# A change to a kernel

A Trainium2 kernel in raw Bass. Each change is traced through the code before it is run; then its result is given, and at the end why.

## The inputs

From the reference program:

~~~python
D_MODEL = 2048
BATCH = 1
SEQ = 256
DEPTH = 2
GRID_W = 64
CTX_LEN = 256
HD = 64
H_A = 8
D_A = H_A * HD
H_B = 12
HKV_B = 4
D_B = H_B * HD
KV_B = HKV_B * HD
H_C = 6
NOPE_C = 128
ROPE_DIM = 64
QK_C = NOPE_C + ROPE_DIM
V_C = 128
D_C = H_C * V_C
Q_LORA = 768
KV_LORA = 512
D_MIX = D_A + D_B + D_C
N_IN = 3 * D_A + D_B + 2 * KV_B + Q_LORA + KV_LORA + ROPE_DIM + D_MIX
NA_ROWS = 8
NA_COLS = 16
SW_WINDOW = 128
SW_BLOCK = 128
Q_BLOCK = 128
ROPE_BASE = 10000.0
ADA_SCALE = 0.5
EPS = 1e-6
NEG_INF = -1e30
DEPTH_2 = 1
N_META = 16
POOL_WIDTH = D_MODEL
POOL_WINDOWS = (2, 4, 8, 16)
N_POOL_GROUPS = len(POOL_WINDOWS)
POOL_GROUP = POOL_WIDTH // N_POOL_GROUPS
CONV_WIDTH = D_MODEL
CONV_K = 3
N_BRANCHES = 2
FFN_HIDDEN = ((8 * D_MODEL // 3 + 255) // 256) * 256
IN_PROJ_WIDTH = POOL_WIDTH + 3 * CONV_WIDTH + N_BRANCHES * D_MODEL
_drawn_inputs = setup_inputs
def setup_inputs(seed=0):
    out = dict(first_inputs(seed))
    for name, value in second_inputs(seed + 1).items():
        if name != "x":
            out[name + "_2"] = value
    return out
def setup_inputs(seed=0):
    import zlib
    import numpy as np
    out = dict(_drawn_inputs(seed))
    spreads = {}
    factors = {'norm_w': 8.0,
     'b_ada': 8.0,
     'qn_a': 8.0,
     'kn_a': 8.0,
     'rpb_a': 8.0,
     'qn_b': 8.0,
     'kn_b': 8.0,
     'sink_b': 8.0,
     'qa_norm': 8.0,
     'kva_norm': 8.0,
     'w_qb': 3.327,
     'qn_c': 8.0,
     'kn_c': 8.0,
     'norm_mix_g_2': 2.993,
     'b_gate_2': 8.0,
     'pool_scale_2': 47.021,
     'norm_ffn_g_2': 20.173,
     'norm_final_g_2': 7.772}
    for name, (base, spread) in spreads.items():
        noise = np.random.default_rng([zlib.crc32(name.encode()), seed]).standard_normal(out[name].shape)
        drawn = base * np.exp(spread * noise) if base else spread * noise
        out[name] = __import__('jax').numpy.asarray(drawn.astype(out[name].dtype))
    for name, factor in factors.items():
        out[name] = (out[name] * factor).astype(out[name].dtype)
    return out
~~~

## The kernel

This version passes the check below. Parts that the changes do not touch are left out, as marked.

~~~python
import concourse.bass as bass
import numpy as np
from concourse import mybir
F32 = mybir.dt.float32
F32R = mybir.dt.float32r
ALU = mybir.AluOpType
ACT = mybir.ActivationFunctionType
AXX = mybir.AxisListType.X
P = 128
D = 2048
DT = D // P
L = 256
DEPTH = 2
HD = 64
H_A, H_B, H_C = 8, 12, 6
NOPE, ROPE = 128, 64
QK_C = NOPE + ROPE
Q_LORA, KV_LORA = 768, 512
GRID_W, NA_COLS, NA_ROWS = 64, 16, 8
SW = 128
META = 16
N2 = META + L
FFN = 5632
FT = FFN // P
WINDOWS = (2, 4, 8, 16)
EPS = 1e-6
NEG = -1e30
BIG = 3e38
CH = 1024
# ... lines 30 to 43 left out
    at, out = 0, {}
# ... lines 45 to 48 left out
CONST, NCONST = table([
    ("ident", P), ("fold", HD), ("band", 5 * P), ("cols", GRID_W), ("cos", 2 * HD), ("sin", 2 * HD), ("mean", 1), ("sum4", 2),
    ("eps", 1)])
PARAM, NPARAM = table([
# ... lines 53 to 59 stand in the diff
        self.sem, self.step, self.n, self.table = nc.alloc_semaphore(name), step, 0, {}
    def up(self, *keys):
        self.n += self.step
        for k in keys:
            self.table[k if isinstance(k, tuple) else (k,)] = self.n
        return self.sem, self.step
    def at(self, *key):
        return self.sem, self.table[key] if Sig.known else 0
    def last(self):
        return self.sem, self.n
class Quiet:
    def then_inc(self, sem, step):
        return self
    def wait_ge(self, sem, n):
        return self
# ... lines 75 to 78 left out
class Group:
    def __init__(self, kind, layer, index, kt, width, cols, n, x, pieces, source, ready=None):
        self.kind, self.layer, self.index, self.kt, self.width, self.cols = kind, layer, index, kt, width, cols
        self.n, self.x, self.pieces, self.source, self.ready = n, x, pieces, source, ready
        self.kpc = CH // width
        self.nch = -(-kt // self.kpc)
        self.base = self.before = self.after = self.id = None
X_KINDS = ("ckv", "cq0", "cq1", "kvb", "qb", "ka", "qa", "va", "wqb", "wkvb")
# ... lines 87 to 100 left out
    for kind, cols, tt in (("ckv", cols_of(ckv, 512), tk), ("cq0", cols_of(cq, 512), tq),
                           ("cq1", cols_of(cq + 512, 256) + hb[8:], tq),
                           ("kvb", cols_of(kb, 256) + cols_of(vb, 256), tk), ("qb", hb[:8], tq),
                           ("ka", cols_of(ka, 512), tk), ("qa", cols_of(qa, 512), tq),
                           ("va", cols_of(va, 512), tk)):
# ... lines 106 to 116 left out
def tail_groups():
    def span(a):
        return [(a, a + 512)]
    mix, ffn = [], []
# ... lines 121 to 129 left out
    for j in range(4):
        mix.append(Group("ga", None, j, DT, 512, span(4 * D + 512 * j), L, "latent", 4, "w_in_2"))
        mix.append(Group("gbr", None, j, DT, 512, span(5 * D + 512 * j), L, "latent", 1, "w_in_2"))
        mix.append(Group("mix", None, j, DT, 512, span(512 * j), L, "conv", 4, "conv_out_w_2",
                         "conv" if j == 0 else None))
    for j in range(4):
        mix.append(Group("wo", None, j, DT, 512, span(512 * j), L, "mixed", 4, "w_o_2", "mixed" if j == 0 else None))
    for g in range(FT // 2):
# ... lines 138 to 144 stand in the diff
        self.kind, self.tile = UNITS[unit]
        self.layer, self.s, self.unit, self.stream, self.qt = layer, s, unit, stream, qt
        self.nk = 256 if stream else 512
        self.k0 = 256 if stream else 0
        self.q0 = 256 * stream + P * qt
# ... lines 150 to 157 left out
class Plan:
# ... lines 159 to 161 left out
        self.queue, self.at, self.left = [], 0, {}
    def add(self, *step):
        self.steps.append(step)
# ... lines 165 to 177 left out
    def gemm(self, groups):
        for _ in self.chunks(groups):
            pass
    def chunks(self, groups, made_before=0):
        for g in groups:
            g.base = 4 * self.turn
            self.turn ^= 1
            g.before, self.owner[g.base] = self.owner[g.base], g
        for g, after in zip(groups, groups[1:] + [None]):
            g.after, g.starts = None, True
            done = 0
            waiting, self.pending = self.pending, []
            made = made_before if g is groups[0] else 0
            for c in range(g.nch):
                if g.ready in ("h", "hn_mix", "hn_ffn", "cq", "y"):
                    upto = min(g.kt, 2 * c + 4)
                    for k in range(made, upto):
                        self.add("make", g, k)
                    made = upto
                if g.kind == "wqb" and (g.index == 1 or g.index == 2 and c == 0):
                    self.add("make_kv", g.layer, 3 * (g.index - 1) + c)
                while len(self.splits) < g.m0 + c + 1 + LEAD and self.at < len(self.queue):
                    self.split()
                if c == g.nch - 1 and after is not None and done == len(waiting):
                    g.after = after
                self.add("chunk", g, c)
                if g.kind in ("wout", "wo", "down") and g.index == 2 and c == 0:
                    self.add("sqrt_table")
                upto = -(-(c + 1) * len(waiting) // g.nch)
                for p in waiting[done:upto]:
                    self.add("evac", *p)
                done = upto
                yield c
            self.pending = [(g, p) for p in range(g.pieces)]
        for g in groups:
            if g.after is not None:
                g.after.starts = False
# ... lines 215 to 221 left out
def make_plan():
    pl = Plan()
    every = []
    layers = [layer_groups(l) for l in range(DEPTH)]
    mix, ffn = tail_groups()
# ... lines 227 to 240 left out
    for _ in range(LEAD):
# ... lines 242 to 247 left out
        for _ in range(n):
# ... lines 249 to 253 left out
    for l, (first, second, third) in enumerate(layers):
# ... lines 255 to 259 left out
        pl.add("barrier", ("gemm", l))
        pl.left[l] = pl.owner
        pl.turn, pl.owner = 0, {0: None, 4: None}
# ... lines 263 to 274 left out
        chunks = pl.chunks(third, 3)
# ... lines 276 to 279 left out
        for _ in chunks:
            pass
        pl.flush()
    pl.add("tail")
# ... lines 284 to 290 stand in the diff
def build(nc, d):
    pl = make_plan()
    S = {}
    def sig(name, step=1):
        S[name] = Sig(nc, name, step)
        return S[name]
    raw_in = [sig(f"raw_in{i}", 16) for i in range(RAW)]
    hi, lo, used, ada_used = sig("hi"), sig("lo"), sig("used"), sig("ada_used")
    a_ev, v_ev, p_ev, e_ev = sig("a_ev"), sig("v_ev"), sig("p_ev"), sig("e_ev")
    scored, turned, valued = sig("scored"), sig("turned"), sig("valued")
    maxed, normed, v_copied, a_copied, exped = (sig(n) for n in ("maxed", "normed", "v_copied", "a_copied", "exped"))
    y_made = sig("y_made")
    param_in, const_in, x_in, meta_in, rope_in = (
        sig(n, 16) for n in ("param_in", "const_in", "x_in", "meta_in", "rope_in"))
    xo_in = {a: sig(f"xo_in{a}", 16) for a in (0, 6, 12)}
# ... lines 306 to 312 stand in the diff
    place = [(nc.sbuf_base + 63) // 64 * 64]
    def region(nbytes):
        at = place[0]
# ... lines 316 to 318 left out
    def sb(name, shape, dt, at):
        return nc.alloc_sbuf_tensor_at("sb_" + name, list(shape), dt, offset=at)
    def own(name, shape, dt=F32):
        return sb(name, shape, dt, region(4 * int(np.prod(shape[1:]))))
    const = own("const", [P, NCONST])
    param = own("param", [P, NPARAM])
# ... lines 325 to 330 left out
    ssq = own("ssq", [P, 8, 8])
    rq = own("rq", [P, 4, 4])
    sk = own("sk", [P, 4])
    rope = own("rope", [P, 4, 2, 2 * HD])
# ... lines 335 to 338 left out
    TB = 2048
    block = region(16 * TB * 2 + 32 * TB + 1024 + 12 * TB)
    HB = 16 * TB
# ... lines 342 to 345 left out
    bias = [sb(f"bias{t}", [P, 9, 256], F32, block + HB + 3 * TB + t * 9 * 1024) for t in range(2)]
    t_at = block + 2 * HB
    T = sb("T", [P, 32, 512], F32, t_at)
# ... lines 349 to 354 left out
    SC = sb("scr", [P, 12, 512], F32, s_at)
# ... lines 356 to 369 left out
    hn_at = block + 2 * FT * N2 * 4
    NH = sb("hn_hi", [P, DT, N2], F32R, hn_at)
    NL = sb("hn_lo", [P, DT, N2], F32R, hn_at + NB)
    t3_at = hn_at + 2 * NB
    res_at = block + 153600 - NB
    assert t3_at + 4 * N2 * 4 <= res_at and block + 5 * NB + 4 * (N2 + 2) * 4 <= hn_at
# ... lines 376 to 383 stand in the diff
        a, b = CONST[name]
        return const[0:rows, a:b]
    def Pm(name, i, n=1):
        a = PARAM[name][0] + i
        return param[:, a:a + n]
    ident = C("ident")
# ... lines 390 to 440 left out
    ada_opens = {8: 0, 20: 1}
    def ada_bank(g):
# ... lines 443 to 449 stand in the diff
                "kvb": (T_KB, Pm("kn_b", l))}
    heads_at = {"qa": (0, 8), "ka": (0, 8), "qb": (0, 8), "cq1": (256, 4), "kvb": (0, 4)}
    rope_kind = {"qb": 0, "cq1": 0, "kvb": 1}
    def squares_of(tag):
        if tag == "x":
            return SC[:, 5, :], [SC[:, 6, :], SC[:, 7, :]], 512, 5, DT
        if tag == 0:
# ... lines 457 to 465 stand in the diff
        return RES[:, k, :] if tag == 1 else RES[:, k, META:]
    def token_tiles(n):
        return [(t, a, min(P, n - a)) for t, a in enumerate(range(0, n, P))]
    def sync_engine(SP):
        SP.dma_start(param[:, :], d["param"]).then_inc(*param_in.up("in"))
        for n, what in enumerate(pl.loads):
            s = n % RAW
            if n >= RAW:
                was = pl.loads[n - RAW]
                if was[0] == "ada":
                    SP.wait_ge(*ada_used.at(was[1], was[2]))
                else:
                    SP.wait_ge(*lo.at(was[0].id, was[1]))
            width = CH
            if what[0] != "ada":
                g, c = what
# ... lines 482 to 489 stand in the diff
        def ada_chunk(g, c, n):
            PE.wait_ge(*raw_in[n % RAW].at(n))
# ... lines 492 to 509 left out
        def mean(tag, buf, first, last, *keys):
            n, bank = squares_of(tag)[2:4]
            for t, a, w in token_tiles(n):
                mm = PE.matmul(PS[0:w, bank, t:t + 1], buf[:, a:a + w], C("mean"), start=first and t == 0, stop=last,
                               skip_group_check=True)
            mm.then_inc(*e_ev.up(*keys))
        def rstd_rows(tag):
            n, bank = squares_of(tag)[2:4]
            PE.wait_ge(*v_ev.at("recip", tag))
            for t, a, w in token_tiles(n):
                mm = PE.matmul(PS[:, bank, a:a + w], ssq[0:w, 0, t:t + 1].to_broadcast([w, P]), ident[0:w, 0:w],
                               start=True, stop=True)
            mm.then_inc(*e_ev.up(("rows", tag)))
        def ready(g, k):
# ... lines 524 to 537 left out
            elif g.ready == "ffn":
                PE.wait_ge(*v_ev.at("ffn", k))
        def banks_left(g):
            for e in drains[g.kind]:
                PE.wait_ge(*{"a": a_ev, "v": v_ev, "p": p_ev}[e].at("free", g.id))
# ... lines 543 to 545 left out
        def chunk(g, c):
            m = g.m0 + c
            s = m % RING
            PE.wait_ge(*lo.at(g.id, c))
# ... lines 550 to 554 left out
            for j, k in enumerate(ks):
                ready(g, k)
                if k == g.kt - 1 and g.after is not None:
# ... lines 558 to 564 stand in the diff
                        xt = slice(P * t, P * t + P)
# ... lines 566 to 571 stand in the diff
                        w = slice(w0 + t * P, w0 + t * P + P)
                        if g.kind == "kpe":
                            PE.matmul(o, whi[:, s, w], xh, start=k == 0, stop=False)
                            mm = PE.matmul(o, whi[:, s, w], xl, start=False, stop=k == g.kt - 1)
                            continue
                        PE.matmul(o, whi[:, s, w], xh, start=k == 0, stop=False)
# ... lines 578 to 583 stand in the diff
                if p == 0:
                    PE.wait_ge(*a_ev.at("kpt", l))
                    for t in range(4):
                        mm = PE.matmul(PS[:, g.base, t * P:t * P + HD], SC[:, 7, t * P:(t + 1) * P], C("fold"), start=True,
                                       stop=True)
                    mm.then_inc(*e_ev.up(("kpt", l)))
            elif g.kind in X_KINDS and g.kind != "va":
# ... lines 591 to 601 left out
                if g.kind in ("wqb", "wkvb"):
                    step = QK_C if g.kind == "wqb" else P
                    for h in range(2):
                        PE.transpose(PS[:, b, h * P:h * P + P], q[:, step * h:step * h + P], ident)
                    mm = PE.transpose(PS[:, b, 2 * P:3 * P], r[:, 0:P], ident)
                else:
# ... lines 608 to 615 stand in the diff
                    PE.wait_ge(*p_ev.at("sq", tag, npool - 1))
                    PE.wait_ge(*v_ev.at("free", before_last(g).id))
                    mean(tag, acc, True, False, ("msq", tag, -1))
                if k >= npool:
                    PE.wait_ge(*a_ev.at("sq", tag, k))
# ... lines 621 to 623 left out
        def attention_left(l, half):
            slots = slots_of(l)
            last = len(slots) - 1
            if half == 0:
                PE.wait_ge(*maxed.at(l, last, 1))
            else:
                PE.wait_ge(*v_copied.at(l, last))
                PE.wait_ge(*a_copied.at(l, last))
                PE.wait_ge(*y_made.at(l, slots[last].unit, slots[last].stream))
                PE.wait_ge(*v_ev.at("ada", 19 if l == 0 else 23))
        def score(l, slots, s):
# ... lines 635 to 644 left out
            if t.kind == "C":
                for h in range(2):
                    head = 2 * t.tile + h
                    PE.matmul(out[h], T[:, T_QN + head, qs], key_nope(head)[:, ks], start=True, stop=True,
                              skip_group_check=True)
# ... lines 650 to 692 left out
        for st in pl.steps:
# ... lines 694 to 705 left out
            elif st[0] == "mean":
                PE.wait_ge(*p_ev.at("sq", "x", DT - 1))
                PE.wait_ge(*const_in.at("in"))
                mean("x", squares_of("x")[0], True, True, ("msq", "x", DT - 1))
            elif st[0] == "layer":
                rstd_rows("x" if st[1] == 0 else 0)
                if st[1] == 0:
                    PE.wait_ge(*v_ev.at("ada", ADA_FIRST - 1))
                    PE.wait_ge(*v_ev.at("rstd", "x"))
                else:
                    PE.wait_ge(*v_ev.at("rstd", 0))
            elif st[0] in ("tail", "ffn"):
# ... lines 718 to 725 stand in the diff
    def o_prior(t):
        if t.stream:
# ... lines 728 to 741 left out
    def scalar_engine(AC):
        def split(m):
# ... lines 744 to 750 left out
            if m >= RING:
                was = pl.splits[m - RING]
                AC.wait_ge(*used.at(was[0].id, was[1]))
# ... lines 754 to 759 left out
        def square(tag, k):
            acc, bufs, n, _, npool = squares_of(tag)
            src = square_source(tag, k)
            if k == 0:
                AC.activation(acc[:, 0:n], src, ACT.Square).then_inc(*a_ev.up(("sq", tag, 0)))
                return
            if k >= 3:
                if k - 2 < npool:
                    AC.wait_ge(*p_ev.at("sq", tag, k - 2))
                else:
                    AC.wait_ge(*e_ev.at("msq", tag, k - 2))
            AC.activation(bufs[k % 2][:, 0:n], src, ACT.Square).then_inc(*a_ev.up(("sq", tag, k)))
        def root(tag):
            n, bank = squares_of(tag)[2:4]
            AC.wait_ge(*e_ev.at("msq", tag, DT - 1))
            full, rest = n // P, n % P
            ins = AC.activation(ssq[:, 0, 0:full], PS[:, bank, 0:full], ACT.Sqrt, bias=C("eps"))
            if rest:
                ins = AC.activation(ssq[0:rest, 0, full:full + 1], PS[0:rest, bank, full:full + 1], ACT.Sqrt,
                                    bias=C("eps", rest))
            ins.then_inc(*a_ev.up(("root", tag)))
        def make_h(l, k):
# ... lines 782 to 789 left out
            AC.wait_ge(*a_ev.last())
            if k == 0 and l:
                AC.wait_ge(*used.at("done", layer_last[l - 1].id))
            AC.activation(HH[:, k, :], SC[:, 3 + i, :], ACT.Copy).then_inc(*a_ev.up(("h", l, k)))
        def make_hn(tag, k):
            n = N2 if tag == "hn_mix" else L
            AC.wait_ge(*v_ev.at("xs", tag, k))
            AC.activation(NH[:, k, 0:n], T2[:, 4 + k % 2, 0:n], ACT.Copy).then_inc(*a_ev.up((tag, k)))
        def evac(g, p):
            l, gid = g.layer, g.id
            if p == 0:
                AC.wait_ge(*used.at("done", gid))
            if g.kind == "z":
# ... lines 803 to 805 left out
                AC.activation(SC[:, 8 + p, 0:g.n], PS[:, g.base + p, 0:g.n], ACT.Silu).then_inc(
# ... lines 807 to 809 left out
            elif g.kind == "va":
                if p < 4:
                    AC.activation(VA[:, p, :], PS[:, g.base + p, :], ACT.Copy).then_inc(
# ... lines 813 to 825 stand in the diff
                    AC.wait_ge(*v_ev.at("zeroed"))
                if k >= 2:
                    AC.wait_ge(*v_ev.at("pooled", k - 2))
                AC.activation(T2[:, 4 * (p % 2), 16 + N2 - g.n:16 + N2], PS[:, g.base + p, 0:g.n], ACT.Copy).then_inc(
                    *a_ev.up(("u", k), *([("free", gid)] if p == 3 else [])))
                AC.wait_ge(*v_ev.at("pool_sum", k))
                AC.activation(PH[:, k, 0:L], T2[:, 4 * (p % 2) + 3, 0:L], ACT.Copy).then_inc(*a_ev.up(("pooled", k)))
            elif g.kind == "gc":
# ... lines 834 to 837 left out
                ins.then_inc(*a_ev.up(("gc", g.index), ("free", gid)))
            elif g.kind == "gb":
                k = 4 * g.index + p
                AC.wait_ge(*v_ev.at("conv_y", k))
                AC.activation(CHI[:, k, 0:L], T3[:, p % 2, 0:L], ACT.Copy).then_inc(*a_ev.up(("conv", k)))
            elif g.kind == "ga":
# ... lines 844 to 846 left out
                AC.activation(T3[:, 2 + p % 2, 0:L], PS[:, g.base + p, 0:L], ACT.Sigmoid,
                              bias=Pm("b_gate", k)).then_inc(
                    *a_ev.up(("ga", k), *([("free", gid)] if p == 3 else [])))
            elif g.kind == "gbr":
                if g.index:
                    AC.wait_ge(*v_ev.at("mix_read", g.index - 1))
                for m in range(4):
                    ins = AC.activation(G4[:, m, 0:L], PS[:, g.base + m, 0:L], ACT.Sigmoid,
                                        bias=Pm("b_gate", DT + 4 * g.index + m))
# ... lines 856 to 870 left out
        def kpe(g, p):
# ... lines 872 to 878 left out
            AC.activation(SC[:, 5, 256 + t * HD:256 + (t + 1) * HD], PS[:, g.base, t * P:t * P + HD], ACT.Square,
                          accum_out=sk[:, t:t + 1]).then_inc(
                *a_ev.up(("sk", l, t), *([("free", g.id)] if t == 3 else [])))
        squared = {}
        def heads(g, p):
            l, nt = g.layer, g.n // P
            if p < nt:
                t = p
                key = (g.id, t)
                sq = SC[:, t % 2, :]
# ... lines 889 to 922 left out
            if t >= 0:
# ... lines 924 to 927 left out
                free = [("free", g.id)] if t == nt - 1 else []
# ... lines 929 to 993 left out
        def att(l, slots, s):
            if 2 <= s < len(slots) + 2:
# ... lines 996 to 998 left out
                if prior is not None:
                    AC.wait_ge(*valued.at(l, prior, t.stream))
                AC.activation(pt_of(t, 1)[:, :, P * t.qt:P * t.qt + P],
                              PS[:, 5, 0:t.nk].rearrange("p (a b) -> p a b", b=P), ACT.Copy).then_inc(
                    *a_copied.up((l, s - 2)))
        for st in pl.steps:
# ... lines 1005 to 1018 left out
            elif st[0] == "layer":
                root("x" if st[1] == 0 else 0)
            elif st[0] == "tail":
                root(1)
# ... lines 1023 to 1029 stand in the diff
                    make_h(g.layer, k)
                elif g.ready == "cq":
                    make_cq(g.layer, k)
# ... lines 1033 to 1061 left out
    def vector_engine(VE):
# ... lines 1063 to 1085 left out
        def rstd(tag, dst):
            n, bank = squares_of(tag)[2:4]
            VE.wait_ge(*a_ev.at("root", tag))
            full, rest = n // P, n % P
            ins = VE.reciprocal(ssq[:, 0, 0:full], ssq[:, 0, 0:full])
            if rest:
                ins = VE.reciprocal(ssq[0:rest, 0, full:full + 1], ssq[0:rest, 0, full:full + 1])
            ins.then_inc(*v_ev.up(("recip", tag)))
            VE.wait_ge(*e_ev.at("rows", tag))
            VE.tensor_copy(dst[:, 0:n], PS[:, bank, 0:n]).then_inc(*v_ev.up(("rstd", tag)))
            VE.wait_ge(*v_ev.last())
# ... lines 1097 to 1103 left out
        def scaled(l, k):
# ... lines 1105 to 1111 left out
        def make_h(l, k):
            if k == 0:
                scaled(l, 0)
            if k + 1 < DT:
                scaled(l, k + 1)
# ... lines 1117 to 1124 stand in the diff
                VE.wait_ge(*v_ev.at(tag, k - 2))
            VE.scalar_tensor_tensor(T2[:, 4 + k % 2, 0:n], RES[:, k, N2 - n:], Pm(wname, k), T2[:, 1, 0:n], ALU.mult,
# ... lines 1127 to 1136 left out
        def evac(g, p):
            l, gid = g.layer, g.id
            if p == 0:
                VE.wait_ge(*used.at("done", gid))
            if g.kind in X_KINDS and g.kind != "va":
                heads(g, p)
            elif g.kind == "wout":
# ... lines 1144 to 1146 left out
                for t in range(1 if l else 2):
                    c = slice(256 * t, 256 * t + 256)
                    o = RES[:, k, META:] if l else T[:, k, c]
# ... lines 1150 to 1162 stand in the diff
                if k == 0:
                    VE.wait_ge(*v_ev.at("hn_mix", DT - 1))
                    for j in range(8):
                        ins = VE.memset(T2[:, j, 0:16], 0.0)
# ... lines 1167 to 1169 left out
                while step < w_:
                    dst = base + 1 + (src - base) % 2
                    a, b = 16 + N2 - g.n + 2 * step - 1, 16 + N2
                    VE.tensor_tensor(T2[:, dst, a:b], T2[:, src, a:b], T2[:, src, a - step:b - step], ALU.add).then_inc(
                        *v_ev.up())
                    VE.wait_ge(*v_ev.last())
                    src, step = dst, step * 2
                VE.scalar_tensor_tensor(T2[:, base + 3, 0:L], T2[:, src, 16 + META:16 + N2], 1.0 / w_,
                                        T2[:, base, 16 + META:16 + N2], ALU.mult, ALU.subtract).then_inc(
                    *v_ev.up(("pool_sum", k)))
                VE.wait_ge(*a_ev.at("pooled", k))
                VE.tensor_tensor(PL[:, k, 0:L], T2[:, base + 3, 0:L], PH[:, k, 0:L].bitcast(F32), ALU.subtract).then_inc(
                    *v_ev.up(("pooled", k)))
            elif g.kind == "ya":
                for m in range(4):
                    k = 4 * g.index + m
                    ins = VE.tensor_scalar(YA[:, k, 0:L], PS[:, g.base + m, 0:L], Pm("pool_scale", k), None, ALU.mult)
                ins.then_inc(*v_ev.up(("ya", g.index), ("free", gid)))
# ... lines 1188 to 1199 left out
                VE.tensor_scalar(Y, CV[:, p, META - 2:N2 - 2], Pm("conv_w", k), None, ALU.mult).then_inc(*v_ev.up())
                for tap in (1, 2):
                    VE.wait_ge(*v_ev.last())
                    VE.scalar_tensor_tensor(Y, CV[:, p, META - 2 + tap:N2 - 2 + tap], Pm("conv_w", DT * tap + k), Y,
                                            ALU.mult, ALU.add).then_inc(*v_ev.up())
# ... lines 1205 to 1238 left out
                VE.tensor_tensor(FL[:, f, 0:L], Y, FH[:, f, 0:L].bitcast(F32), ALU.subtract).then_inc(*v_ev.up(("ffn", f)))
        def heads(g, p):
            l, nt = g.layer, g.n // P
            if p < nt:
                t = p
                key = (g.id, t)
                sq, q, r = SC[:, t % 2, :], SC[:, 2 + t % 3, :], SC[:, 5 + t % 2, :]
# ... lines 1246 to 1327 left out
            if t >= 0:
                key = (g.id, t)
                free = [("free", g.id)] if t == nt - 1 else []
# ... lines 1331 to 1411 left out
        for st in pl.steps:
# ... lines 1413 to 1450 left out
            elif st[0] == "rq":
                VE.tensor_tensor(rq[:, :, 0], rq[:, :, 0], rq[:, :, 1], ALU.add).then_inc(*v_ev.up(("rq_sum", st[1])))
# ... lines 1453 to 1467 stand in the diff
            layer_last[g.layer] = g
    def pool_engine(PO):
        def square(tag, k):
            acc, bufs, n, _, npool = squares_of(tag)
            if 1 <= k < npool:
                PO.wait_ge(*a_ev.at("sq", tag, k))
                if k > 1:
                    PO.wait_ge(*p_ev.last())
                PO.tensor_tensor(acc[:, 0:n], acc[:, 0:n], bufs[k % 2][:, 0:n], ALU.add).then_inc(*p_ev.up(("sq", tag, k)))
        def load_rope(l):
            PO.dma_start(rope[:, :, :, :].rearrange("p a b c -> p (a b c)"), d["rope"][l]).then_inc(*rope_in.up(l))
        def make_rope(l):
            PO.wait_ge(*rope_in.at(l))
            for j, name in enumerate(("cos", "sin")):
                v = rope[:, :, j, :]
                PO.tensor_tensor(v, v, C(name).unsqueeze(1).to_broadcast([P, 4, 2 * HD]), ALU.mult).then_inc(*p_ev.up())
            PO.wait_ge(*p_ev.last())
            for kind, scale in ((0, HD ** -0.5), (2, QK_C ** -0.5)):
                v = rope[:, kind, :, :]
                PO.tensor_scalar(v, v, float(scale), None, ALU.mult).then_inc(*p_ev.up(("rope", l)))
            PO.wait_ge(*p_ev.last())
        def swap(dst, src, n, kind, t, *keys):
            w_ = rope[:, kind, 1, t * HD:(t + 1) * HD].rearrange("p (b c) -> p b c", c=32)
            PO.wait_ge(*p_ev.last())
# ... lines 1492 to 1539 left out
        def load_x(l, a, b):
            n, src = (L, d["x1"]) if l else (2 * L, d["x"])
            PO.dma_start(T[:, 16 + a:16 + b, 0:n], src[:, a:b, 0:n]).then_inc(*xo_in[a].up(l))
        def load_bias(l, t):
            PO.dma_start(bias[t][:, 0:8, :].rearrange("p a b -> p (a b)"), d["bias"][l, t]).then_inc(*bias_in[t].up(l))
            PO.memset(bias[t][:, 8, :], 0.0).then_inc(*p_ev.up())
        def mask_bias(l, t):
            PO.wait_ge(*bias_in[t].at(l))
            v = bias[t][:, 0:8, :].rearrange("p a (b c) -> p (a b) c", c=GRID_W)
            PO.tensor_tensor(v, v, C("cols").unsqueeze(1).to_broadcast([P, 4 * H_A, GRID_W]), ALU.add).then_inc(
                *p_ev.up(("bias", l, t)))
        for st in pl.steps:
            if st[0] == "start":
                PO.memset(cond[:, :, :], 0.0).then_inc(*p_ev.up(("cond0",)))
                PO.dma_start(const[:, :], d["const"]).then_inc(*const_in.up("in"))
                PO.dma_start(T[:, 0:16, :], d["x"]).then_inc(*x_in.up("in"))
# ... lines 1556 to 1560 left out
            elif st[0] == "evac":
# ... lines 1562 to 1564 left out
                    PO.wait_ge(*a_ev.at("z", g.layer, i))
                    PO.dma_start(d["z"][i][:, 0:g.n], SC[:, 8 + p, 0:g.n]).then_inc(*z_out[p].up((g.layer, g.index)))
                elif g.kind == "kpe":
# ... lines 1568 to 1575 stand in the diff
                for i in range(2):
                    load_z(l, i)
                for t in range(2):
# ... lines 1579 to 1588 left out
            elif st[0] == "attended":
                l, slots = st[1:]
                last = slots[-1]
                PO.wait_ge(*valued.at(l, last.unit, last.stream))
# ... lines 1593 to 1599 left out
                else:
                    PO.wait_ge(*y_made.at(l, last.unit, last.stream))
                    PO.dma_start(RES[:, :, 0:META], d["meta"]).then_inc(*meta_in.up("in"))
# ... lines 1603 to 1619 left out
def constants():
    c = np.zeros((P, NCONST), np.float32)
    def put(name, v):
        a, b = CONST[name]
        c[:v.shape[0], a:b] = v
    i = np.arange(P)
    put("ident", np.eye(P, dtype=np.float32))
    put("fold", np.tile(np.eye(HD, dtype=np.float32), (2, 1)))
    q = np.arange(L)
    band = np.where(np.abs(q[:, None] - q[None, :]) <= SW, 0.0, NEG).astype(np.float32)
    b = np.zeros((P, 5 * P), np.float32)
    b[:, 0:P] = band[P:, :P]
    b[:, 2 * P:3 * P] = band[:P, P:]
    put("band", b)
    qc = i % GRID_W
    start = np.clip(qc - NA_COLS // 2, 0, GRID_W - NA_COLS)[:, None]
    kc = np.arange(GRID_W)[None, :]
    put("cols", np.where((kc >= start) & (kc < start + NA_COLS), 0.0, NEG).astype(np.float32))
    t = np.arange(L)
    nf = ROPE // 4
    inv = np.float32(10000.0) ** (-np.arange(nf, dtype=np.float32) / np.float32(nf))
    ar = (t // GRID_W).astype(np.float32)[:, None] * inv
    ac = (t % GRID_W).astype(np.float32)[:, None] * inv
    ang = np.concatenate([ar, ar, ac, ac], axis=-1)
    sign = np.where(np.arange(HD) // 16 % 2 == 0, -1.0, 1.0).astype(np.float32)
    put("cos", np.cos(ang).astype(np.float32).reshape(2, P, HD).transpose(1, 0, 2).reshape(P, 2 * HD))
    put("sin", (np.sin(ang).astype(np.float32) * sign).reshape(2, P, HD).transpose(1, 0, 2).reshape(P, 2 * HD))
    put("mean", np.full((P, 1), 1 / D, np.float32))
    sum4 = np.zeros((P, 2), np.float32)
    for s in range(2):
        sum4[s::32, s] = 1
    put("sum4", sum4)
    put("eps", np.full((P, 1), EPS, np.float32))
    return c
def pack(inputs):
    f = {k: np.asarray(v) for k, v in inputs.items()}
    loads = make_plan().loads
    stream = np.zeros((len(loads), P, CH), np.float32)
# ... lines 1658 to 1660 left out
    for n, what in enumerate(loads):
        if what[0] == "ada":
            g, c = what[1:]
            w = f["w_ada"][g // 12]
            k0, nk, cols, width = 2 * c, 2, [(g % 12 * 512, g % 12 * 512 + 512)], 512
        else:
# ... lines 1667 to 1672 left out
            k0, nk, cols, width = c * g.kpc, min(g.kpc, g.kt - c * g.kpc), g.cols, g.width
        blk = w[k0 * P:(k0 + nk) * P].reshape(nk, P, -1)
        dst = stream[n, :, :nk * width].reshape(P, nk, width)
        at = 0
# ... lines 1677 to 1679 left out
    par = np.zeros((P, NPARAM), np.float32)
    def put(name, v):
        a, b = PARAM[name]
        par[:, a:b] = v
    def cols(v):
        return v.reshape(-1, P).T
    put("b_ada", cols(f["b_ada"]))
    put("norm_w", cols(f["norm_w"]))
    for n in ("qn_a", "kn_a", "qn_b", "kn_b"):
        put(n, np.tile(f[n].T, (2, 1)))
    put("qa_norm", cols(f["qa_norm"]))
    put("kva_norm", cols(f["kva_norm"]))
    for n in ("qn", "kn"):
        put(n + "_n", f[n + "_c"][:, :NOPE].T)
        put(n + "_r", np.tile(f[n + "_c"][:, NOPE:].T, (2, 1)))
    put("sink", np.broadcast_to(f["sink_b"][:, B_ORDER].reshape(1, -1), (P, 2 * H_B)))
    cond = np.stack([f["c"][0], f["c_ctx"]], axis=-1).reshape(DT, P, 2)
    put("cond", cond.transpose(1, 0, 2).reshape(P, -1))
    put("norm_mix", cols(f["norm_mix_g_2"]))
    put("b_gate", cols(f["b_gate_2"]))
# ... lines 1700 to 1706 stand in the diff
    metaT = tokens(f["meta_tokens_2"])
    pad = np.zeros((DEPTH, H_A, 2 * NA_ROWS - 1, 2 * GRID_W - 1), np.float32)
    pad[..., GRID_W - NA_COLS:GRID_W + NA_COLS - 1] = f["rpb_a"]
    bias = np.zeros((DEPTH, 2, 2, GRID_W, H_A, 4, GRID_W), np.float32)
# ... lines 1711 to 1716 left out
    bias = bias.reshape(DEPTH, 2, P, H_A * 256)
    swap = [j + 16 if j % 32 < 16 else j - 16 for j in range(HD)]
    rope = np.zeros((DEPTH, P, 4, 2, 2, HD), np.float32)
    for j, w in enumerate((f["qn_b"], f["kn_b"], f["qn_c"][:, NOPE:], f["kn_c"][:, NOPE:])):
# ... lines 1721 to 1732 stand in the diff
    from concourse.bass_utils import run_bass_kernel_spmd
    nc = bacc.Bacc("TRN2", target_bir_lowering=False, num_devices=1)
    arrays = pack(inputs)
# ... lines 1736 to 1739 stand in the diff
~~~

## The check

Each version is built for the chip and then run in the instruction-level simulator with its race detector on. The run must end, and the outputs must be finite and agree with the reference within bounds. A version can fail by a data race, a semaphore race, a deadlock, NaN or inf, wrong values, a read of memory that it has not written, or a refusal by the build. The simulator fills memory that was never written with NaN and refuses most reads of bytes that still belong to an earlier tile. The race detector takes semaphore waits and drains, with what follows from them, as order. Queue order serves between TensorE's matmuls and transposes, except in the row-tile case below; on another engine it does not order a compute instruction's write after an earlier compute instruction's read, whatever the distance. It also counts as data races, when nothing orders them, two engines on one PSUM bank and 32-partition quadrant, reads included; two matmuls from different row tiles of one tiling mode into one bank and quadrant; and two Pool instructions in which different Q7 cores both read or both write the same 16 partitions, the cores being counted from each operand's start partition. A wait on an engine's compute instruction covers its earlier compute instructions. Most reads of SBUF or PSUM bytes last written under another tensor's name are refused, padding included.

## Change 1, to the kernel above

~~~diff
--- before.py
+++ after.py
@@ -53,7 +53,7 @@
     ("b_ada", 2 * 48), ("norm_w", 2 * DT), ("qn_a", 2), ("kn_a", 2), ("qn_b", 2), ("kn_b", 2),
     ("qa_norm", 2 * 6), ("kva_norm", 2 * 4), ("qn_n", 2), ("qn_r", 2), ("kn_n", 2), ("kn_r", 2),
     ("sink", 2 * H_B), ("cond", 2 * DT), ("norm_mix", DT), ("b_gate", 2 * DT),
-    ("pool_scale", DT), ("conv_w", 3 * DT), ("norm_ffn", DT), ("norm_final", DT)])
+    ("pool_scale", DT), ("conv_w", 3 * DT), ("norm_ffn", DT)])
 class Sig:
     known = False
     def __init__(self, nc, name, step=1):
@@ -138,7 +138,7 @@
         ffn.append(Group("ffn", None, g, DT, 512, [(256 * g, 256 * g + 256), (FFN + 256 * g, FFN + 256 * g + 256)], L,
                          "hn", 2, "w_gate_up_2", "hn_ffn" if g == 0 else None))
     for j in range(4):
-        ffn.append(Group("down", None, j, FT, 512, span(512 * j), L, "ffn", 4, "w_down_2", "ffn" if j == 0 else None))
+        ffn.append(Group("down", None, j, FT, 512, span(512 * j), L, "ffn", 1, "w_down_2", "ffn" if j == 0 else None))
     return mix, ffn
 class Slot:
     def __init__(self, layer, s, unit, stream, qt, streams):
@@ -284,7 +284,10 @@
     pl.gemm(mix)
     pl.flush()
     pl.add("ffn")
-    pl.gemm(ffn)
+    chunks = pl.chunks(ffn)
+    for n, _ in enumerate(chunks):
+        if n == 8 * (FT // 2):
+            pl.add("gain", ffn[FT // 2 - 1])
     pl.flush()
     pl.add("final")
     return pl
@@ -306,7 +309,7 @@
     bias_in = [sig(f"bias_in{t}", 16) for t in range(2)]
     z_out = [sig(f"z_out{m}", 16) for m in range(4)]
     z_in = [sig(f"z_in{m}", 16) for m in range(2)]
-    x_out = sig("x_out", 16)
+    x_out, gain_in = sig("x_out", 16), sig("gain_in", 16)
     out_out = [sig(f"out_out{j}", 16) for j in range(4)]
     by_engine = {"PE": (used, ada_used, e_ev, scored, turned, valued), "AC": (hi, a_ev, a_copied, exped),
                  "VE": (lo, v_ev, maxed, normed, v_copied, y_made), "PO": (p_ev,)}
@@ -376,8 +379,9 @@
     RES = sb("res", [P, DT, N2], F32, res_at)
     T2 = sb("tmp2", [P, 8, N2 + 16], F32, block + 3 * NB)
     T3 = sb("tmp3", [P, 4, N2], F32, t3_at)
-    T4 = sb("tmp4", [P, 4, N2], F32, hn_at)
-    SCALED = sb("scaled", [P, DT, L], F32, hn_at + 4 * N2 * 4)
+    OUT = sb("result", [P, 2, D], F32, hn_at)
+    GAIN = sb("gain", [P, D], F32, hn_at + 8 * D)
+    SQ = sb("sq", [P, 512], F32, hn_at + 12 * D)
     CV = sb("cv", [P, 4, N2 + 2], F32, block + 5 * NB)
     PS = nc.alloc_psum_tensor("ps", [P, 8, 512], F32)
     def C(name, rows=P):
@@ -443,7 +447,7 @@
         return 6 + g % 2 if g < ADA_FIRST else 7
     drains = {"z": "a", "kpe": "a", "ckv": "av", "cq0": "av", "cq1": "av", "kvb": "av", "qb": "av", "ka": "av",
               "qa": "av", "va": "a", "wqb": "av", "wkvb": "av", "wout": "v", "u": "a", "gc": "a", "ya": "v", "v": "v",
-              "gb": "v", "ga": "a", "gbr": "a", "mix": "v", "wo": "v", "ffn": "av", "down": "v"}
+              "gb": "v", "ga": "a", "gbr": "a", "mix": "v", "wo": "v", "ffn": "av", "down": "av"}
     def norm_tiles(l):
         return {"qa": (T_QA, wq[:, 4 * l:4 * l + 1]), "ka": (T_KA, Pm("kn_a", l)),
                 "qb": (T_QB, wq[:, 4 * l + 1:4 * l + 2]), "cq1": (T_QB + 4, wq[:, 4 * l + 1:4 * l + 2]),
@@ -457,9 +461,7 @@
             return SC[:, 5, :], [SC[:, 6, :], SC[:, 7, :]], 512, 3, DT - 4
         if tag == 1:
             return T[:, 0, :], [T[:, 2, :], T[:, 3, :]], N2, 3, DT - 4
-        if tag == "wo":
-            return T2[:, 0, 0:N2], [T2[:, 2, 0:N2], T2[:, 3, 0:N2]], L, 3, DT - 4
-        return T4[:, 0, :], [T4[:, 2, :], T4[:, 3, :]], L, 3, DT - 4
+        return T2[:, 0, 0:N2], [T2[:, 2, 0:N2], T2[:, 3, 0:N2]], L, 3, DT - 4
     def square_source(tag, k):
         if tag == "x" or tag == 0:
             return T[:, k, :]
@@ -482,8 +484,9 @@
                 width = min(g.kpc, g.kt - c * g.kpc) * g.width
             SP.dma_start(raw[:, s, 0:width], d["stream"][n][:, 0:width]).then_inc(*raw_in[s].up(n))
         for j in range(4):
-            SP.wait_ge(*v_ev.at("final", j))
-            SP.dma_start(d["out"][:, 4 * j:4 * j + 4, :], SCALED[:, 4 * j:4 * j + 4, :]).then_inc(*out_out[j].up("out"))
+            t, part = j % 2, slice(1024 * (j // 2), 1024 * (j // 2) + 1024)
+            SP.wait_ge(*(a_ev if t else v_ev).at("final", t, j // 2))
+            SP.dma_start(d["out"][:, t, part], OUT[:, t, part]).then_inc(*out_out[j].up("out"))
         for j in range(4):
             SP.wait_ge(*out_out[j].at("out"))
     def tensor_engine(PE):
@@ -558,7 +561,7 @@
                     banks_free(g.after)
                 w0 = j * g.width
                 xh, xl = parts(g, k)
-                if g.kind in X_KINDS:
+                if g.kind in X_KINDS or g.kind == "down":
                     wh, wl = whi[:, s, w0:w0 + g.width], wlo[:, s, w0:w0 + g.width]
                     for t in range(g.n // P):
                         o = PS[:, g.base + t, 0:g.width]
@@ -566,6 +569,8 @@
                         PE.matmul(o, xh[:, xt], wh, start=k == 0, stop=False)
                         PE.matmul(o, xh[:, xt], wl, start=False, stop=False)
                         mm = PE.matmul(o, xl[:, xt], wh, start=False, stop=k == g.kt - 1)
+                    if g.kind == "down" and k == 0:
+                        residual(g)
                 else:
                     for t in range(g.width // P):
                         o = PS[:, g.base + t, 0:g.n]
@@ -578,6 +583,11 @@
                         PE.matmul(o, whi[:, s, w], xl, start=False, stop=False)
                         mm = PE.matmul(o, wlo[:, s, w], xh, start=False, stop=k == g.kt - 1)
             mm.then_inc(*used.up((g.id, c), *([("done", g.id)] if c == g.nch - 1 else [])))
+        def residual(g):
+            for t in range(2):
+                for i in range(4):
+                    PE.matmul(PS[:, g.base + t, i * P:i * P + P], RES[:, 4 * g.index + i, META + P * t:META + P * t + P],
+                              ident, start=False, stop=False, skip_group_check=True)
         def evac(g, p):
             l = g.layer
             if g.kind == "kpe":
@@ -608,8 +618,8 @@
                     for i in range(2 if g.kind == "kvb" else 4):
                         mm = PE.transpose(PS[:, b, i * P:i * P + P], q[:, i * P:i * P + P], ident)
                 mm.then_inc(*e_ev.up(("pb", *key)))
-            elif g.kind in ("wout", "wo", "down"):
-                tag = {"wout": l, "wo": "wo", "down": "down"}[g.kind]
+            elif g.kind in ("wout", "wo"):
+                tag = {"wout": l, "wo": "wo"}[g.kind]
                 k = 4 * g.index + p
                 acc, bufs, _, bank, npool = squares_of(tag)
                 if k == npool:
@@ -718,8 +728,6 @@
                 tag = 1 if st[0] == "tail" else "wo"
                 rstd_rows(tag)
                 PE.wait_ge(*v_ev.at("rstd", tag))
-            elif st[0] == "final":
-                rstd_rows("down")
             elif st[0] == "barrier":
                 barrier(None, "PE", st[1])
     O_BANK = 6
@@ -813,13 +821,26 @@
                         *a_ev.up(("va", l, p), *([("free", gid)] if p == 3 else [])))
             elif g.kind in X_KINDS:
                 heads(g, p)
-            elif g.kind in ("wout", "wo", "down"):
-                tag = {"wout": l, "wo": "wo", "down": "down"}[g.kind]
+            elif g.kind in ("wout", "wo"):
+                tag = {"wout": l, "wo": "wo"}[g.kind]
                 k = 4 * g.index + p
                 AC.wait_ge(*v_ev.at("x", tag, k))
                 if tag == 1 and k == 0:
                     AC.wait_ge(*meta_in.at("in"))
                 square(tag, k)
+            elif g.kind == "down":
+                for t in range(2):
+                    if t == 1:
+                        AC.wait_ge(*v_ev.at("gained", g.index, 1))
+                    AC.wait_ge(*a_ev.last())
+                    AC.activation(SQ[:, :], PS[:, g.base + t, :], ACT.Square,
+                                  accum_out=ssq[:, 1 + t, g.index:g.index + 1]).then_inc(
+                        *a_ev.up(("square", g.index, t), *([("free", gid)] if t else [])))
+                    if g.index == 3:
+                        AC.wait_ge(*a_ev.last())
+                        AC.wait_ge(*v_ev.at("partial"))
+                        AC.activation(ssq[:, 1 + t, 5:6], ssq[:, 1 + t, 3:4], ACT.Sqrt, bias=ssq[:, 1 + t, 4:5],
+                                      scale=1.0 / D).then_inc(*a_ev.up(("root", "down", t)))
             elif g.kind == "u":
                 k = 4 * g.index + p
                 if k == 0:
@@ -1023,7 +1044,11 @@
             elif st[0] == "ffn":
                 root("wo")
             elif st[0] == "final":
-                root("down")
+                AC.wait_ge(*v_ev.at("recip", "down", 1))
+                for j in range(2):
+                    part = slice(1024 * j, 1024 * j + 1024)
+                    AC.activation(OUT[:, 1, part], OUT[:, 1, part], ACT.Copy, scale=ssq[:, 2, 6:7]).then_inc(
+                        *a_ev.up(("final", 1, j)))
             elif st[0] == "make":
                 g, k = st[1:]
                 if g.ready == "h":
@@ -1117,8 +1142,29 @@
             VE.wait_ge(*a_ev.at("h", l, k))
             VE.tensor_tensor(HL[:, k, :], SC[:, 3 + k % 2, :], HH[:, k, :].bitcast(F32), ALU.subtract).then_inc(
                 *v_ev.up(("h", l, k)))
-        def scaled_out(k):
-            VE.tensor_scalar(SCALED[:, k, :], RES[:, k, META:], Pm("norm_final", k), None, ALU.mult).then_inc(*v_ev.up())
+        def gained(g, t):
+            c = slice(512 * g.index, 512 * g.index + 512)
+            VE.tensor_tensor(OUT[:, t, c], PS[:, g.base + t, :], GAIN[:, c], ALU.mult).then_inc(
+                *v_ev.up(("gained", g.index, t), *([("free", g.id)] if t == 0 else [])))
+        def down(g):
+            if g.index == 0:
+                VE.wait_ge(*gain_in.at("in"))
+            gained(g, 1)
+            VE.wait_ge(*a_ev.at("square", g.index, 0))
+            if g.index == 3:
+                recip_down(0)
+            gained(g, 0)
+            if g.index == 2:
+                VE.wait_ge(*a_ev.at("square", 2, 1))
+                rest = ssq[:, 1:3, 4]
+                VE.tensor_tensor(rest, ssq[:, 1:3, 0], ssq[:, 1:3, 1], ALU.add).then_inc(*v_ev.up())
+                VE.wait_ge(*v_ev.last())
+                VE.tensor_tensor(rest, rest, ssq[:, 1:3, 2], ALU.add).then_inc(*v_ev.up())
+                VE.wait_ge(*v_ev.last())
+                VE.tensor_scalar(rest, rest, 1.0 / D, EPS, ALU.mult, ALU.add).then_inc(*v_ev.up(("partial",)))
+        def recip_down(t):
+            VE.wait_ge(*a_ev.at("root", "down", t))
+            VE.reciprocal(ssq[:, 1 + t, 6:7], ssq[:, 1 + t, 5:6]).then_inc(*v_ev.up(("recip", "down", t)))
         def scaled_hn(tag, k):
             n, wname = (N2, "norm_mix") if tag == "hn_mix" else (L, "norm_ffn")
             if k >= 2:
@@ -1150,13 +1196,12 @@
                     ins = VE.scalar_tensor_tensor(o, PS[:, g.base + p, c], ada[:, 48 * l + 2 * DT + k, t:t + 1],
                                                   T[:, 16 + k, c], ALU.mult, ALU.add)
                 ins.then_inc(*v_ev.up(("x", l, k), *([("free", gid)] if p == 3 else [])))
-            elif g.kind in ("wo", "down"):
+            elif g.kind == "down":
+                down(g)
+            elif g.kind == "wo":
                 k = 4 * g.index + p
                 VE.tensor_tensor(RES[:, k, META:], RES[:, k, META:], PS[:, g.base + p, 0:L], ALU.add).then_inc(
                     *v_ev.up(("x", g.kind, k), *([("free", gid)] if p == 3 else [])))
-                if g.kind == "down" and k < DT - 4:
-                    VE.wait_ge(*v_ev.last())
-                    scaled_out(k)
             elif g.kind == "u":
                 k, w_ = 4 * g.index + p, WINDOWS[g.index]
                 base = 4 * (p % 2)
@@ -1453,15 +1498,12 @@
             elif st[0] == "barrier":
                 barrier(VE, "VE", st[1])
             elif st[0] == "final":
-                VE.wait_ge(*v_ev.at("x", "down", DT - 1))
-                for k in range(DT - 4, DT):
-                    scaled_out(k)
+                recip_down(1)
                 VE.wait_ge(*v_ev.last())
-                rstd("down", T4[:, 1, :])
-                for j in range(4):
-                    o = SCALED[:, 4 * j:4 * j + 4, :]
-                    VE.tensor_tensor(o, o, T4[:, 1, 0:L].unsqueeze(1).to_broadcast([P, 4, L]), ALU.mult).then_inc(
-                        *v_ev.up(("final", j)))
+                for j in range(2):
+                    part = slice(1024 * j, 1024 * j + 1024)
+                    VE.tensor_scalar(OUT[:, 0, part], OUT[:, 0, part], ssq[:, 1, 6:7], None, ALU.mult).then_inc(
+                        *v_ev.up(("final", 0, j)))
     layer_last = [None] * DEPTH
     for g in pl.groups:
         if g.kind == "wout" and g.index == 3:
@@ -1568,8 +1610,11 @@
                     kpe(g, p)
                 elif g.kind in X_KINDS and g.kind != "va":
                     heads(g, p)
-                elif g.kind in ("wout", "wo", "down"):
-                    square({"wout": g.layer, "wo": "wo", "down": "down"}[g.kind], 4 * g.index + p)
+                elif g.kind in ("wout", "wo"):
+                    square({"wout": g.layer, "wo": "wo"}[g.kind], 4 * g.index + p)
+            elif st[0] == "gain":
+                PO.wait_ge(*used.at("done", st[1].id))
+                PO.dma_start(GAIN[:, :], d["gain"]).then_inc(*gain_in.up("in"))
             elif st[0] == "barrier":
                 barrier(PO, "PO", st[1])
                 l = st[1][1]
@@ -1700,7 +1745,6 @@
     put("pool_scale", cols(f["pool_scale_2"]))
     put("conv_w", cols(f["conv_w_2"]))
     put("norm_ffn", cols(f["norm_ffn_g_2"]))
-    put("norm_final", cols(f["norm_final_g_2"]))
     def tokens(x):
         return np.ascontiguousarray(x.T.reshape(DT, P, -1).transpose(1, 0, 2))
     xT = tokens(np.concatenate([f["x"][0], f["ctx"][0]], axis=0))
@@ -1721,12 +1765,13 @@
         rope[:, :, j, 0] = w[:, None, None, :]
         rope[:, :, j, 1] = w[:, swap][:, None, None, :]
     rope = rope.reshape(DEPTH, P, 16 * HD)
-    return {"stream": stream, "x": xT, "meta": metaT, "const": constants(), "param": par, "rope": rope, "bias": bias}
+    return {"stream": stream, "x": xT, "meta": metaT, "const": constants(), "param": par, "rope": rope, "bias": bias,
+            "gain": np.ascontiguousarray(np.broadcast_to(f["norm_final_g_2"].reshape(1, D), (P, D)))}
 def program(nc, arrays):
     d = {n: nc.dram_tensor(f"in_{n}", v.shape, F32, kind="ExternalInput").ap() for n, v in arrays.items()}
     d["z"] = nc.dram_tensor("z_scratch", (DT, P, 512), F32, kind="Internal").ap()
     d["x1"] = nc.dram_tensor("x_scratch", (P, DT, 512), F32, kind="Internal").ap()
-    d["out"] = nc.dram_tensor("out", (P, DT, L), F32, kind="ExternalOutput").ap()
+    d["out"] = nc.dram_tensor("out", (P, 2, D), F32, kind="ExternalOutput").ap()
     build(nc, d)
 def kernel(**inputs):
     import concourse.bacc as bacc
@@ -1736,4 +1781,4 @@
     program(nc, arrays)
     r = run_bass_kernel_spmd(nc, [{f"in_{n}": v for n, v in arrays.items()}], core_ids=[0])
     out = r.results[0]["out"]
-    return np.ascontiguousarray(out.transpose(1, 0, 2).reshape(D, L).T).reshape(1, L, D)
+    return np.ascontiguousarray(out.transpose(1, 0, 2)).reshape(1, L, D)
~~~

### Trace

1. Hunks in order.
- `PARAM` and `pack` drop `norm_final`; offsets come from `table`.
- `down` groups get `pieces` 1; a `"gain"` step is added at chunk 88.
- New semaphore `gain_in`; `OUT`, `GAIN`, `SQ` replace `T4`, `SCALED` at `hn_at`.
- `drains["down"]` becomes `"av"`; `squares_of` loses `T4`.
- SP stores `OUT[:, t, part]` after `("final", t, j // 2)`.
- PE: `down` takes the token-major branch, `residual(g)` adds `RES`; the `"down"` mean and `rstd_rows` go.
- AC: Square into `SQ` with sums in `ssq`, Sqrt, final scale of tile 1.
- VE: `gained`, `down`, `recip_down`, final scale of tile 0.
- PO: loads `GAIN`. Host: `gain` input, output (P, 2, D).

2. Space. `NB` is left out; `NL` at `hn_at + NB` behind `NH` [P, 16, 272] fp32 fits 17408. `hn_at = block + 2*44*272*4 = block + 95744`; `t3_at = block + 130560`; `res_at = block + 136192`. Relative to `hn_at`: `OUT` 0..16384 (inside `NH`), `GAIN` 16384..24576 (end of `NH`, start of `NL`), `SQ` 24576..26624 (inside `NL`, which ends at 34816). None reaches `T3` or `RES`. Each name is written before it is read: `GAIN` by the DMA, `OUT` by `gained`, and `SQ` is never read.

3. The gain step. An ffn group has `kpc` 2, `nch` 8; 22 groups yield n = 0..175. So n = 88 is chunk 0 of ffn group 11, not the first `down` chunk, which is n = 176. `FT // 2 = 22` and `8 * 22 = 176`: step 1 misread it as 88. The step follows chunk 0 of `down` 0, and `ffn[21]` is the last ffn group. `PO.wait_ge(*used.at("done", st[1].id))` waits for that group's last matmul, which covers every PE read of `NH`/`NL`. The AC and VE writes of `NH`/`NL` were waited on by PE through `ready` before those reads. The DMA overwrite is ordered, and VE reads `GAIN` only after `gain_in.at("in")` = 16, at index 0.

4. `residual`. For k = 0, each t runs `start=True` on `PS[:, g.base + t, 0:512]`, writing all 512 columns on 128 partitions. The Trainium skill, PSUM page, states that a matmul without `first_mm` adds where the bit is set, and these bits are all set. `RES[:, 4j+i, META+128t : +128]` as the stationary operand against `ident` gives [token, feature], the layout of the bank. Both operands are F32, like `SC` with `C("fold")`, and N = 128 fits a bank. `RES` was last written by VE in the `wo` evac; later VE instructions (`("ffn", k)`) are waited on by `ready`, and that wait covers the earlier writes. For index 1..3 the same PE queue is already past that wait. `mm` still names the last `xl` matmul of the chunk's second k, so `used.up` sits after the residual matmuls. `parts(g, k)` is left out.

5. PSUM banks in the evac. Both engines wait for `("done", gid)` at p = 0. VE reads bank base+1 in `gained(g, 1)`, while AC reads base+0. AC reads base+1 only after `v_ev.at("gained", index, 1)`; VE reads base+0 only after `a_ev.at("square", index, 0)`. No bank has two engines at once. `"free"` is raised on AC at t = 1 and on VE at t = 0, each engine's last PSUM read, matching `"av"`. Groups alternate bases 0/4, so banks 0,1 and 4,5.

6. Deadlock test, index 3. AC: square t0, then waits for `"partial"`, then Sqrt t0. `"partial"` comes from VE's `down` at index 2, which needs `("square", 2, 1)`, earlier on AC. VE: `gained(g, 1)` needs only `done`; then square t0, `root` t0, reciprocal, `gained(g, 0)`. AC t1 waits for `gained(3, 1)`, already issued ahead of VE's waits. Final: `recip_down(1)` needs `("root", "down", 1)`; AC's final waits for `("recip", "down", 1)`. No cycle forms. With pieces 1 and `nch` 22, `upto = ceil((c+1)/22) = 1` at c = 0, so each evac follows chunk 0 of the next group, and `g.after` is set at c = 21.

7. Same-engine order on AC. `SQ` is rewritten by each Square, and `AC.wait_ge(*a_ev.last())` stands before each one. The Sqrt reads `ssq[:, 1+t, 3:4]` after another `a_ev.last()`, which names the Square just issued. `SQ` overlays `NL`, whose readers finished before `done` of `down` 0.

8. Same-engine order on VE. The three `rest` instructions are separated by `v_ev.last()`. The first reads columns 0 and 1, the second column 2, all covered by `("square", 2, 1)`. `recip_down(0)` writes column 6 of row 1 and `gained(g, 0)` next touches only `OUT`, `GAIN` and PSUM. The final scale reads `ssq[:, 1, 6:7]` and `OUT[:, 0]` after `v_ev.last()`. AC's final rewrite of `OUT[:, 1]` waits for `("recip", "down", 1)`, the latest VE instruction, which covers all `gained`. The two final halves are disjoint.

9. `ssq` rows 1 and 2. Could earlier attention readers or writers race the new writes? Those uses are in lines left out, but they precede the PE waits on `rstd` at `"tail"` and `"ffn"`, which lead to `done`. Does `accum_out` add onto old contents? The Trainium skill does not say; `kpe` writes `sk[:, t:t+1]` in both layers with the same form, and each new column 0..3 is written once. Columns 4, 5, 6 are written before they are read.

10. Arithmetic. `partial = (s0+s1+s2)/D + EPS`; Sqrt gives `sqrt(s3/D + partial)`, the RMS over 2048 features of residual plus down. `OUT = x * gain * 1/rms`. The bias is a [128,1] SBUF pointer and the scale an immediate. The final `ACT.Copy` takes a pointer `scale`; the ScalarE tables page says Copy gets special operand handling without listing it, so legality of a pointer scale there stays a small open risk. `gained` has one PSUM input, which VE allows.

11. Removed waits. Gone are `("x", "down", k)`, `("sq", "down", …)`, `("msq", "down", …)`, `("root", "down")` and `("rows", "down")`; the printed users all went with them. `sqrt_table` for `down` index 2 remains; its body is left out.

12. Stores. j = 0..3 give (t, half) = (0,0), (1,0), (0,1), (1,1), waiting on VE for t = 0 and AC for t = 1, under the keys raised there. `out[p, t, :]` is token 128t + p, and `transpose(1, 0, 2).reshape(1, L, D)` restores that order.

13. Forecast. No fault shows in the printed lines. The riskiest new access is the `GAIN` DMA over `NH`/`NL`, closed by `PO.wait_ge(*used.at("done", st[1].id))`; next come the crossed bank reads, closed by the `"gained"` and `"square"` waits. Remaining doubt lies in the pointer-scale Copy and the lines left out. A pass is expected.

Verdict before the run: it passes the check (chance of passing: 77 in 100).

### Result

The version passed the check. It also gave the right result on a Trainium2 chip.

## Why change 1 passed

A near version failed with a data race:

~~~text
RaceCondition: Single-core race (core 0)
READ(sb_ssq_57) without proper synchronization with prior op WRITE(sb_ssq_57) which is DVE instruction #2655, but this READ is only synchronized with DVE instructions through #2654.
Prior Instruction I-34249 : DVE Reciprocal wait:S[a_ev]>=773 out=[dt.float32@sb_ssq_57_set+14:[[64, 128], [1, 1]]] in=[dt.float32@sb_ssq_57_set+13:[[64, 128], [1, 1]]]  update:S[v_ev]++1
[cut]
~~~

From that version to this one:

~~~diff
--- before.py
+++ after.py
@@ -1500,4 +1500,5 @@
             elif st[0] == "final":
                 recip_down(1)
+                VE.wait_ge(*v_ev.last())
                 for j in range(2):
                     part = slice(1024 * j, 1024 * j + 1024)
~~~

The tightest spot is the final scale of tile 0 on VectorE. `recip_down(0)`, run inside `down` at index 3, writes `ssq[:, 1, 6:7]`; the `"final"` step reads it as the per-partition scalar of `VE.tensor_scalar(OUT[:, 0, part], ...)`. Writer and reader share a queue, and `VE.wait_ge(*v_ev.last())` after `recip_down(1)` orders them.

The near version lacks exactly that line. Its message names a Reciprocal writing offset 14 of `sb_ssq` from offset 13. With `ssq` shaped [P, 8, 8], these are row 1, columns 6 and 5, so this is `recip_down(0)`. The reader is cut from the message; after that line the only VectorE instructions of the `"final"` step are the two `tensor_scalar` calls, and both read `ssq[:, 1, 6:7]`. It was synchronized only through #2654, which fits `gained(g, 1)` just before the reciprocal: that wait comes back through AC's `("root", "down", 1)`.

The rule comes from the message and the check's description: a VectorE read after an earlier VectorE instruction's write of the same bytes needs a semaphore wait or an explicit drain that covers the write. The Trainium skill, "VectorE: DVE Perf Modes", also measures stale scalar reads between consecutive DVE ops, but says one intervening DVE op removes them. Here `gained(g, 0)` and `recip_down(1)` lie between, so the message is stricter than the page. No run of the near version on a chip is shown.

The trace in hindsight. Step 8 decided it: "reads `ssq[:, 1, 6:7]` and `OUT[:, 0]` after `v_ev.last()`". Step 13 did not rank this access among the riskiest.

Step 1 is false: "added at chunk 88"; `8 * (FT // 2)` is 8 × 22 = 176. Step 3 takes up the 88 ("n = 88 is chunk 0 of ffn group 11") and then corrects step 1. Step 6 overstates: "each evac follows chunk 0 of the next group" does not hold for `down` 3, which has no next group and whose evac is still pending when `pl.flush()` is called.

The result settles step 10's doubt on the pointer `scale` of `ACT.Copy` and step 9's on `accum_out`, for this version. Step 2 rested on the left-out `NB`, steps 3 and 4 on left-out parts of `ready` and `parts`, step 9 on left-out `ssq` users, and step 11 on `sqrt_table`.

To carry over. When a raw Bass change adds a small statistic that VectorE writes and a later VectorE instruction reads as a pointer scalar, find the semaphore wait that covers the writer. Follow waits that return through another engine to the last VectorE instruction they reach, since they may stop one short.
